# A change to a kernel

A Trainium2 kernel in raw Bass. Each change is traced through the code before it is run; then its result is given, and at the end why.

## The inputs

From the reference program:

~~~python
D_MODEL = 2048
BATCH = 1
SEQ = 256
DEPTH = 1
N_BRANCH = 4
BRANCH_WIDTH = D_MODEL // 4
LRU_WIDTH = BRANCH_WIDTH
LRU_BLOCKS = 8
LRU_BLOCK_DIM = LRU_WIDTH // LRU_BLOCKS
LRU_CONV = 4
LRU_C = 8.0
POOL_WIDTH = BRANCH_WIDTH
POOL_WINDOWS = (2, 4, 8, 16)
POOL_GROUPS = 4
POOL_GROUP_DIM = POOL_WIDTH // POOL_GROUPS
SCONV_WIDTH = BRANCH_WIDTH
SCONV_K = 3
ATTN_HEADS = 8
HEAD_DIM = BRANCH_WIDTH // ATTN_HEADS
ATTN_WIDTH = ATTN_HEADS * HEAD_DIM
Q_BLOCK = 128
D_FF = 4 * D_MODEL
EPS = 1e-6
IN_SIZES = (LRU_WIDTH, POOL_WIDTH, 3 * SCONV_WIDTH, 3 * ATTN_WIDTH, ATTN_HEADS, N_BRANCH * D_MODEL)
N_IN = sum(IN_SIZES)
HEAD_DIM_2 = 128
DIL_GROUPS = ((128, 1), (512, 4), (2048, 16))
HEADS_PER_DIL_GROUP = 4
N_HEADS_A = HEADS_PER_DIL_GROUP * len(DIL_GROUPS)
N_HEADS_B = 4
WIDTH_A = N_HEADS_A * HEAD_DIM_2
WIDTH_B = N_HEADS_B * HEAD_DIM_2
A_OUT = HEADS_PER_DIL_GROUP * HEAD_DIM_2
D_IN = 3 * WIDTH_A + 3 * WIDTH_B + 2 * D_MODEL
D_FF_2 = 5632
CONV_WIDTH = 3
def setup_inputs(seed=0):
    out = dict(first_inputs(seed))
    for name, value in second_inputs(seed + 1).items():
        if name != "x":
            out[name + "_2"] = value
    return out
def setup_inputs(seed=0):
    import zlib
    import numpy as np
    out = dict(_drawn_inputs(seed))
    spreads = {}
    factors = {'lru_br': 40.266, 'lru_bi': 28.859, 'q_norm_g': 4.137, 'k_norm_g': 4.253, 'conv_b_2': 8.0}
    for name, (base, spread) in spreads.items():
        noise = np.random.default_rng([zlib.crc32(name.encode()), seed]).standard_normal(out[name].shape)
        drawn = base * np.exp(spread * noise) if base else spread * noise
        out[name] = __import__('jax').numpy.asarray(drawn.astype(out[name].dtype))
    for name, factor in factors.items():
        out[name] = (out[name] * factor).astype(out[name].dtype)
    return out
~~~

## The kernel

This version passes the check below. Parts that the changes do not touch are left out, as marked.

~~~python
from contextlib import ExitStack
import numpy as np
import concourse.bass as bass
from concourse import mybir
F32 = mybir.dt.float32
F32R = mybir.dt.float32r
ACT = mybir.ActivationFunctionType
ALU = mybir.AluOpType
AX = mybir.AxisListType
P = 128
S = 256
D = 2048
KT = D // P
BW = 512
BT = BW // P
DFF = 8192
DFF2 = 5632
N_F = 4096
N_G = 4104
HEADS = 8
HD = 64
N_G2 = 6144
SLOTS = 4
GROUPS = 3
EPS = 1e-6
NEG = -1.0e30
RING = 4
LEAD = 3
TINY = 2.0 ** -116
HD2_SCALE = 128.0 ** -0.5
def param_columns():
    sizes = [("g_mix", 16), ("g_mlp", 16), ("g_mix_pre2", 16), ("g_mix_post2", 16), ("g_ffn_pre2", 16),
             ("g_ffn_post2", 16), ("lru_conv_w", 16), ("lru_conv_b", 4), ("lru_br", 4), ("lru_bi", 4),
             ("lru_lambda", 4), ("pool_scale", 4), ("sconv_w", 12), ("q_g", 1), ("k_g", 1), ("forget_b", 1),
             ("conv_w2", 3 * 88), ("conv_b2", 88)]
    at, cols = 0, {}
    for name, n in sizes:
        cols[name] = at
        at += n
    return cols, at
def slope(head):
    return float(np.float32(2.0) ** np.float32(-8.0 * (head + 1) / (SLOTS * GROUPS)))
def constants():
    p = np.arange(P)[:, None]
    f = np.arange(P)[None, :]
    ident = (p == f)
    ones = np.ones((P, P))
    common = np.concatenate([ident, ones], 1).astype(np.float32)
    same_head = (p // HD == f // HD)
    causal = np.where(f <= p, 0.0, NEG)
# ... lines 51 to 59 stand in the diff
        ok = (dist >= 0) & (dist % dil == 0) & (dist <= span)
        groups.append(np.where(ok, -dist, NEG))
    strict = p < f
    before01 = np.concatenate([strict, np.ones((P, P))], 1)
# ... lines 64 to 70 stand in the diff
        self.quarter, self.group, self.half = quarter, group, half
        self.piece0 = self.unit0 = self.bodies = self.copied0 = 0
        self.count0 = {}
ADDS = {
    "scaled": {"gate": [1, 1, 1, 1], "up": [1, 1], "upconv": [1, 1], "final": [1, 1]},
    "acted": {"up": [1, 1], "upconv": [1, 1], "final": [1, 1]},
    "conv_base": {"upconv": [1, 1]},
    "conv_tap": {"upconv": [2, 2]},
    "conv_done": {"upconv": [0, 1]},
    "merged": {"branch4s": [0, 0, 0, 1], "branch2s": [0, 1, 0, 1], "resid": [1, 1], "accsq": [1, 1, 1, 1]},
    "high_out": {"branch4s": [0, 0, 0, 1], "branch2s": [0, 1, 0, 1], "up": [1, 1], "resid": [1, 1],
                 "upconv": [0, 1]},
    "squared": {"resid": [1, 1], "mix": [1, 1], "accsq": [1, 1, 1, 1]},
    "sq_added": {"resid": [1, 1], "mix": [1, 1], "accsq": [1, 1, 1, 1]},
}
def folded(ph, j):
    return ph.kind.startswith("branch") or ph.kind == "ple" or last_direct(ph, j)
def last_direct(ph, j):
    return ph.name in ("w_out2_end", "ffn_down2_end") and j == ph.U - 1
def plan():
    ph = [Phase("proj", 2, 2, 4, name="proj_0"), Phase("proj", 8, 2, 4, name="proj_a"),
          Phase("proj", 6, 2, 4, name="proj_b")]
    for step, q in (("gates", 0), ("gates", 1), ("mix", 0), ("mix", 1),
                    ("gates", 2), ("mix", 2), ("gates", 3), ("mix", 3)):
        if step == "gates":
            ph.append(Phase("gate", 8, 2, 4, name=f"gates_a{q}", quarter=q))
        else:
            ph.append(Phase("branch4s" if q == 3 else "branch4", 8, 4, 1, name=f"mix_a{q}", quarter=q))
    ph.append(Phase("resid", 8, 2, 4, name="w_out"))
    for g in range(4):
        ph.append(Phase("up", 8, 2, 4, name=f"mlp_up{g}", group=g))
        ph.append(Phase("resid" if g == 3 else "accum", 8, 2, 4, name=f"mlp_down{g}", group=g))
    for h in range(2):
        ph.append(Phase("proj", 8, 2, 4, name=f"slots{h}", half=h))
        ph.append(Phase("proj", 1, 1, 4, name=f"slots{h}_end", half=h))
    ph.append(Phase("proj", 6, 2, 4, name="stick"))
    for h in range(2):
        ph.append(Phase("gate", 8, 4, 4, name=f"gates_b{h}", half=h))
        ph.append(Phase("branch2s" if h else "branch2", 8, 4, 1, name=f"mix_b{h}", half=h))
    ph.append(Phase("mix", 6, 2, 4, name="w_out2"))
    ph.append(Phase("mix", 2, 2, 4, name="w_out2_end"))
    ph.append(Phase("ple", 2, 2, 0, name="ple0", half=0))
    for g, n in enumerate((8, 8, 6)):
        ph.append(Phase("upconv", 2 * n, 2, 4, name=f"ffn_up{g}", group=g))
        if g == 2:
            ph.append(Phase("accsq", 4, 4, 3, name="ffn_down2", group=g))
# ... lines 117 to 147 left out
    return buf[:, bass.ds(at, n), :]
def tile(buf, at):
    return tiles(buf, at).rearrange("p o n -> p (o n)")
def flat3(buf, t):
    return buf[:, t:t + 3, :].rearrange("p o n -> p (o n)").rearrange("p (e n) -> p e n", e=2)
def zview(buf, t):
    return buf[:, t:t + 2, :].rearrange("p o n -> p (o n)")[:, 0:3 * P]
def build(nc, A, out):
    PH = plan()
    BY = {x.name: x for x in PH}
    COL, NPAR = param_columns()
    with ExitStack() as ctx:
        def sb(name, shape, dt=F32):
            return ctx.enter_context(nc.sbuf_tensor(name, shape, dt))
        def sem(name):
            return ctx.enter_context(nc.semaphore(name))
        raw = sb("raw", [P, RING, 4 * S])
        wh = sb("w_high", [P, RING, 4 * S], F32R)
        wl = sb("w_low", [P, RING, 4 * S], F32R)
        act_a = sb("act_a", [P, KT, 2 * S], F32R)
        act_b = sb("act_b", [P, KT, 2 * S], F32R)
        G = sb("gates", [P, 32, S])
        PJ = sb("proj", [P, 34, S])
        par = sb("params", [P, NPAR])
        common = sb("common", [P, 2 * P])
        cbuf = sb("small_ops", [P, 2192])
        bcopy = sb("bcopy", [P, 2, 2, S])
        summ = sb("summ", [P, 2, 2, S])
        sqt = sb("sqt", [P, 2, 2, S])
        sqacc = sb("sqacc", [P, 2, S])
        rstd = sb("rstd", [P, S])
        rms_buf = sb("rms", [P, S])
        stat = sb("stat", [P, 84])
        wf_s = sb("w_f_split", [P, 2, KT, HEADS], F32R)
        ps = ctx.enter_context(nc.psum_tensor("ps_gemm", [P, 2, 2, 2 * S], F32))
        pm = ctx.enter_context(nc.psum_tensor("ps_small", [P, 4, 2 * S], F32))
        ident, ones = common[:, 0:P], common[:, P:2 * P]
        wr_bd = cbuf[:, 0:512].rearrange("p (c n) -> p c n", c=4)
        wi_bd = cbuf[:, 512:1024].rearrange("p (c n) -> p c n", c=4)
        pool_w = cbuf[:, 1024:1536].rearrange("p (c n) -> p c n", c=4)
        w_f = cbuf[:, 1536:1664].rearrange("p (k n) -> p k n", k=KT)
        same_head = cbuf[:, 1664:1792]
        mask3 = cbuf[:, 1792:2176]
        inv16 = cbuf[:, 2176:2192]
        dist = cbuf[:, 0:768].rearrange("p (g n) -> p g n", g=GROUPS)
# ... lines 193 to 199 stand in the diff
        def pcol(name, i=0):
            c = COL[name]
            if isinstance(i, int):
                return par[:, c + i:c + i + 1]
            return par[:, bass.ds(i + c, 1)]
        MERGE_A = ["mix_a0", "mix_a1", "gates_a2", "mix_a2", "gates_a3"]
        MERGE_B = ["mix_b0", "gates_b1"]
        raw_full = [sem(f"raw_full{s}") for s in range(RING)]
        high_ready = sem("high_ready")
        split_done = sem("split_done")
        w_used = sem("w_used")
        b_copied = sem("b_copied")
        summed = sem("summed")
        epi_done = sem("epi_done")
        step = {k: sem(k) for k in ADDS}
# ... lines 215 to 222 stand in the diff
        sq0_ready, sq0_added, hi0, lo0 = sem("sq0_ready"), sem("sq0_added"), sem("hi0"), sem("lo0")
        acc_reset, ssq_ready, rms_ready, rstd_ready = (
            sem("acc_reset"), sem("ssq_ready"), sem("rms_ready"), sem("rstd_ready"))
        act_chain, dve_chain, pool_chain = sem("act_chain"), sem("dve_chain"), sem("pool_chain")
        chain = {"act": 0, "dve": 0, "pool": 0}
        act_gate, pool_gate = sem("act_gate"), sem("pool_gate")
        zeroed, bd_zeroed = sem("zeroed"), sem("bd_zeroed")
        y_high, y_done = sem("y_high"), sem("y_done")
        wf_high, wf_low = sem("wf_high"), sem("wf_low")
        f_logits, f_biased, f_log, cum_ready, cumt_ps, cumt_ready = (
            sem(n) for n in ("f_logits", "f_biased", "f_log", "cum_ready", "cumt_ps", "cumt_ready"))
        nscale_ready, sp_exp = sem("nscale_ready"), sem("sp_exp")
        lru_base, lru_u, lru_ps, lru_act, lru_pre, lru_sqrt, lru_h = (
            sem(n) for n in ("lru_base", "lru_u", "lru_ps", "lru_act", "lru_pre", "lru_sqrt", "lru_h"))
        win_ready, pooled, pool_ps, pool_y = (sem(n) for n in ("win_ready", "pooled", "pool_ps", "pool_y"))
        sc_z, sc_base, sc_y = sem("sc_z"), sem("sc_base"), sem("sc_y")
        at_sq, at_ssq, at_rms, at_qk, at_vps, at_v = (
            sem(n) for n in ("at_sq", "at_ssq", "at_rms", "at_qk", "at_vps", "at_v"))
        at_lg, at_max, at_exp, at_ri, at_p, at_pt, at_ptc, at_o = (
            sem(n) for n in ("at_lg", "at_max", "at_exp", "at_ri", "at_p", "at_pt", "at_ptc", "at_o"))
        b_q, b_vps, b_v, b_lg, b_max, b_exp, b_ri, b_p, b_pt, b_ptc, b_o = (
            sem("b_" + n) for n in ("q", "vps", "v", "lg", "max", "exp", "ri", "p", "pt", "ptc", "o"))
        s_q, s_vps, s_v = sem("s_q"), sem("s_vps"), sem("s_v")
        s_z, s_abs, s_ln, s_lnb, s_suf, s_logw, s_w, s_o = (
            sem("s_" + n) for n in ("z", "abs", "ln", "lnb", "suf", "logw", "w", "o"))
        m_high, m_low = sem("m_high"), sem("m_low")
        p_high, p_low, in_ple, ple_ps = sem("p_high"), sem("p_low"), sem("in_ple"), sem("ple_ps")
        pn_gain, pn_t, pn_r_dve, pn_r_pool, pn_high, pn_low, pn_sq, pn_added = (
            sem("pn_" + n) for n in ("gain", "t", "r_dve", "r_pool", "high", "low", "sq", "added"))
        def rows(w):
            return w.rearrange("(t p) n -> p t n", p=P)
        W = {k: rows(A[k]) for k in ("w_in", "w_branch", "w_out", "w_mlp_up", "w_mlp_down", "w_in_2",
                                     "w_branch_a_2", "w_branch_b_2", "w_out_2", "w_up_2", "w_down_2",
                                     "w_ple_in_2", "w_ple_gate_2")}
        x_v = rows(A["x_t"])
        p_v = rows(A["p_t"])
        out_v = rows(out)
        def source(ph, i, j, s):
            u = i * ph.U + j
            n, q = ph.name, ph.quarter
            k0 = 4 * s
            if n == "proj_0":
                w, c = "w_in", u * 256
            elif n == "proj_a":
                w, c = "w_in", u * 256 + 512
            elif n == "proj_b":
                w, c = "w_in", u * 256 + 2560
# ... lines 270 to 273 left out
            elif n.startswith("gates_b"):
                w, c = "w_in_2", i * D + (N_G2 + ph.half * 1024 + j * 256)
            elif n.startswith("gates_a"):
                w, c = "w_in", i * D + (N_G + q * 512 + j * 256)
            elif n.startswith("mix_b"):
                w, c = ("w_branch_a_2", "w_branch_b_2")[j % 2], i * 512 + (ph.half * 1024 + j // 2 * 256)
            elif n.startswith("mix_a"):
                w, c, k0 = "w_branch", i * 256 + q * 512, 4 * j
# ... lines 282 to 285 left out
            elif n.startswith("ffn_up"):
                w, c = "w_up_2", i * 256 + (j * DFF2 + ph.group * D)
            elif n.startswith("mlp_up"):
                w, c = "w_mlp_up", u * 256 + ph.group * D
# ... lines 290 to 328 left out
        def threaded(eng, pending, ph, piece, stages, started=0, once=None):
# ... lines 330 to 334 left out
            first = max(ahead - 1 if ph.ppu > 1 else ahead, started)
            for u in range(started, first):
# ... lines 337 to 339 left out
            for u in range(first, ahead):
# ... lines 341 to 438 left out
        def _(sp):
            sp.sem_inc(split_done, RING)
            ng = COL["g_mlp"]
            sp.dma_start(par[:, 0:ng], A["params"][:, 0:ng]).then_inc(in_gain, 16)
# ... lines 443 to 454 left out
            for s in range(1, 4):
                x_chunk(s + 1, 4 * s, 4)
                if s == 3:
                    sp.dma_start(common[:], A["common"]).then_inc(in_common, 16)
                    sp.dma_start(par[:, ng:NPAR], A["params"][:, ng:NPAR]).then_inc(in_par, 16)
# ... lines 460 to 478 left out
        def _(pe):
# ... lines 480 to 482 left out
            def piece(ph, x_in, need, i, j, s, need_tile=None):
# ... lines 484 to 489 left out
                for k in range(4):
# ... lines 491 to 493 left out
                    first = s == 0 and k == 0
                    final = s == ph.ppu - 1 and k == 3
                    for t in range(2):
                        o = k * S + t * P
                        if folded(ph, j):
                            nc.tensor.matmul(ps[:, g, t, 0:S], wh[:, at, o:o + P], high(x),
                                             start=first, stop=False, skip_group_check=True)
                            nc.tensor.matmul(ps[:, g, t, 0:S], wh[:, at, o:o + P], x[:, S:2 * S],
                                             start=False, stop=False, skip_group_check=True)
                        else:
                            nc.tensor.matmul(ps[:, g, t, :], wh[:, at, o:o + P], x,
                                             start=first, stop=False, skip_group_check=True)
# ... lines 506 to 576 left out
            pe.wait_ge(in_common, 16)
# ... lines 578 to 580 left out
            for k in range(KT):
                nc.tensor.matmul(pm[0:HEADS, 0, 0:S], wf_s[:, 0, k, :], act_a[:, k, 0:S], start=(k == 0), stop=False)
                nc.tensor.matmul(pm[0:HEADS, 0, 0:S], wf_s[:, 0, k, :], act_a[:, k, S:2 * S], start=False,
                                 stop=False)
                last = nc.tensor.matmul(pm[0:HEADS, 0, 0:S], wf_s[:, 1, k, :], act_a[:, k, 0:S], start=False,
                                        stop=(k == KT - 1))
            last.then_inc(f_logits, 1)
            fill = straight([(BY["proj_b"], from_buf(act_a), None), (BY["gates_a0"], from_buf(act_a), None),
                             (BY["gates_a1"], from_buf(act_a), None)])
            pe.wait_ge(in_c1, 21 * 16)
            for c in range(BT):
                take(fill, 3)
                pe.wait_ge(lru_u, 3 * (c + 1))
                if c:
                    pe.wait_ge(lru_act, c)
                nc.tensor.matmul(pm[:, 1, 0:S], wr_bd[:, c, :], tile(G, 16), start=True, stop=True)
                nc.tensor.matmul(pm[:, 1, S:2 * S], wi_bd[:, c, :], tile(G, 16), start=True,
                                 stop=True).then_inc(lru_ps, 1)
                pe.wait_ge(pooled, c + 1)
                if c:
                    pe.wait_ge(pool_y, c)
                nc.tensor.matmul(pm[:, 2, 0:S], pool_w[:, c, :], tile(G, 25), start=True,
                                 stop=True).then_inc(pool_ps, 1)
                if c == 0:
                    pe.wait_ge(cum_ready, 1)
                    for q in range(2):
                        last = nc.tensor.transpose(pm[:, 0, 256 + 8 * q:264 + 8 * q],
                                                   PJ[0:HEADS, 32, q * P:q * P + P], ident[0:HEADS, 0:HEADS])
                    last.then_inc(cumt_ps, 1)
                take(fill, 3)
            pe.wait_ge(cumt_ready, 1)
            for c in range(BT):
                take(fill, 2)
                pe.wait_ge(at_sq, c + 1)
                if c:
                    pe.wait_ge(y_high, 12 + c)
                nc.tensor.matmul(pm[:, 0, :], same_head, G[:, 16:18, :].rearrange("p o n -> p (o n)"),
                                 start=True, stop=True).then_inc(at_ssq, 1)
                if c:
                    pe.wait_ge(at_max, c)
                else:
                    pe.wait_ge(lru_act, BT)
                for q in range(2):
                    last = nc.tensor.transpose(pm[:, 1, q * P:q * P + P], PJ[:, 28 + c, q * P:q * P + P], ident)
                last.then_inc(at_vps, 1)
                take(fill, 6)
                pe.wait_ge(at_qk, c + 1)
                pe.wait_ge(at_v, c + 1)
# ... lines 629 to 643 stand in the diff
                                            stop=True)
                last.then_inc(at_lg, 1)
                take(fill, 5 if c + 1 < BT else 4)
                pe.wait_ge(at_p, c + 1)
                for e in range(2):
                    for b in range(3):
                        last = nc.tensor.transpose(pm[:, 2 + e, b * P:b * P + P],
                                                   flat3(G, 26)[:, e, b * P:b * P + P], ident)
                last.then_inc(at_pt, 1)
                take(fill, 3 if c + 1 < BT else 2)
                pe.wait_ge(at_ptc, c + 1)
                for e in range(2):
                    qk = slice(HD * e, HD * e + HD)
                    pt = flat3(G, 29)[:, e]
                    nc.tensor.matmul(pm[qk, 0, 0:P], G[:, 22, qk], pt[:, 0:P], start=True, stop=True)
                    nc.tensor.matmul(pm[qk, 0, P:S], G[:, 22, qk], pt[:, P:2 * P], start=True, stop=False)
                    last = nc.tensor.matmul(pm[qk, 0, P:S], G[:, 22, P + HD * e:P + HD * e + HD], pt[:, 2 * P:3 * P],
                                            start=False, stop=True)
                last.then_inc(at_o, 1)
            take(fill)
            for q in range(4):
                if q > 1:
                    units(BY[f"gates_a{q}"], from_buf(act_a))
                def need_y(i, j, s):
                    pe.wait_ge(y_done, 16)
                units(BY[f"mix_a{q}"], lambda i, j, k: act_b[:, 4 * j + k, :], need_y)
            def after_phase(name, extra=None):
                src = BY[name]
                def need(i, j, s):
                    done = (src.unit0 + min(src.units, 2 * (s + 1))) if src.kind != "upconv" else (
                        src.unit0 + min(src.units, 4 * (s + 1)))
                    if extra:
                        extra(s)
                    pe.wait_ge(epi_done, done + 2)
                return need
            def need_m(i, j, s):
                if s < 3:
                    pe.wait_ge(m_low, 4 * (s + 1))
                else:
                    pe.wait_ge(epi_done, BY["mix_a3"].unit0 + 8 + 2)
            units(BY["w_out"], from_buf(act_a), need_m)
            for g in range(4):
                if g == 0:
                    units(BY["mlp_up0"], from_buf(act_b), after_phase("w_out"),
                          lambda: ssq(1, sq_added, BY["w_out"].count0["sq_added"] + 8 + 2))
# ... lines 689 to 694 left out
            pe.wait_ge(in_c2, 16)
# ... lines 696 to 779 left out
            def need_pn(first):
                def need(s, j, k):
                    pe.wait_ge(pn_low, first + 4 * s + k + 1)
# ... lines 783 to 800 left out
        def _(act):
            def link(ins):
                chain["act"] += 1
                ins.then_inc(act_chain, 1)
                act.wait_ge(act_chain, chain["act"])
# ... lines 806 to 817 left out
            def epilogue(ph, i, j):
# ... lines 819 to 840 left out
                elif k == "resid":
# ... lines 842 to 905 left out
            def rms(n):
# ... lines 907 to 909 left out
                nc.scalar.activation(rms_t, pm[:, 3, 0:S], ACT.Sqrt, scale=1.0 / D, bias=eps_t).then_inc(rms_ready, 1)
# ... lines 911 to 927 left out
            act.wait_ge(in_par, 16)
# ... lines 929 to 935 left out
            act.wait_ge(in_wf, 16)
            nc.scalar.copy(wf_s[:, 0], w_f).then_inc(wf_high, 1)
# ... lines 938 to 941 left out
            link(nc.scalar.activation(stat[:, 0:4], lam, ACT.Abs))
            link(nc.scalar.activation(stat[:, 4:8], stat[:, 0:4], ACT.Exp, scale=-1.0))
            nc.scalar.activation(stat[:, 8:12], stat[:, 4:8], ACT.Ln, bias=1.0).then_inc(sp_exp, 1)
            act.wait_ge(f_biased, 1)
            link(nc.scalar.activation(G[0:HEADS, 30, :], PJ[0:HEADS, 32, :], ACT.Abs))
            link(nc.scalar.activation(G[0:HEADS, 30, :], G[0:HEADS, 30, :], ACT.Exp, scale=-1.0))
            nc.scalar.activation(G[0:HEADS, 30, :], G[0:HEADS, 30, :], ACT.Ln, bias=1.0).then_inc(f_log, 1)
            act.wait_ge(nscale_ready, 1)
            for c in range(BT):
# ... lines 951 to 954 left out
                act.wait_ge(sc_z, c + 1)
# ... lines 956 to 958 left out
                act.wait_ge(lru_ps, c + 1)
# ... lines 960 to 980 left out
            for c in range(BT):
# ... lines 982 to 993 left out
                act.wait_ge(at_max, c + 1)
# ... lines 995 to 1007 left out
                take(fill, 8 if c + 1 < BT else 6)
                act.wait_ge(at_o, c + 1)
                link(nc.scalar.copy(G[:, 23, :], pm[:, 0, 0:S]))
# ... lines 1011 to 1048 left out
            for half in range(2):
                f = ((7, 11), (5, 6))[half]
                for e in range(2):
# ... lines 1052 to 1062 left out
                    link(nc.scalar.copy(PJ[:, 25, :], pm[:, 3, 0:S]))
                    nc.scalar.copy(act_a[:, h, 0:S], PJ[:, 25, :]).then_inc(y_high, 1)
            take(fill, 2)
            for h in range(SLOTS):
# ... lines 1067 to 1069 left out
                link(nc.scalar.activation(l3, z3, ACT.Abs))
                link(nc.scalar.activation(l3, l3, ACT.Exp, scale=-1.0))
# ... lines 1072 to 1078 left out
                link(nc.scalar.copy(PJ[:, 28, :], pm[:, 2, 0:S]))
# ... lines 1080 to 1083 left out
            def ple_high(half, before):
                act.wait_ge(in_p, 16)
# ... lines 1086 to 1141 left out
        def _(dve):
            def link(ins):
                chain["dve"] += 1
                ins.then_inc(dve_chain, 1)
                dve.wait_ge(dve_chain, chain["dve"])
# ... lines 1147 to 1156 left out
            def epilogue(ph, i, j):
# ... lines 1158 to 1188 left out
                if k in ("proj", "gate", "up", "upconv"):
                    dve.wait_ge(summed, n + 1 + 2)
                    r2 = rstd[:].unsqueeze(1).to_broadcast([P, 2, S])
# ... lines 1192 to 1199 left out
                if k == "resid":
# ... lines 1201 to 1301 left out
            dve.wait_ge(in_par, 16)
# ... lines 1303 to 1309 left out
            nc.vector.tensor_tensor(wf_s[:, 1], w_f, wf_s[:, 0].bitcast(F32), ALU.subtract).then_inc(wf_low, 1)
# ... lines 1311 to 1314 left out
            dve.wait_ge(in_c1, 21 * 16)
            link(nc.vector.memset(onesrow, 1.0))
            lam = par[:, COL["lru_lambda"]:COL["lru_lambda"] + 4]
            link(nc.vector.tensor_scalar(stat[:, 16:20], lam, -1.0, 0.0, ALU.mult, ALU.max))
            dve.wait_ge(sp_exp, 1)
            link(nc.vector.tensor_tensor(stat[:, 16:20], stat[:, 16:20], stat[:, 8:12], ALU.add))
# ... lines 1321 to 1323 left out
            link(nc.vector.tensor_tensor(PJ[0:HEADS, 32, :], pm[0:HEADS, 0, 0:S], rstd[0:HEADS, :], ALU.mult))
            nc.vector.tensor_scalar(PJ[0:HEADS, 32, :], PJ[0:HEADS, 32, :], par[0:HEADS, COL["forget_b"]:COL["forget_b"] + 1],
                                    None, ALU.add).then_inc(f_biased, 1)
            dve.wait_ge(f_log, 1)
            link(nc.vector.scalar_tensor_tensor(out=G[0:HEADS, 31, :], in0=PJ[0:HEADS, 32, :], scalar=0.0,
                                                in1=G[0:HEADS, 30, :], op0=ALU.min, op1=ALU.subtract))
            link(nc.vector.tensor_tensor_scan(PJ[0:HEADS, 32, :], G[0:HEADS, 12, :], G[0:HEADS, 31, :], 0.0,
                                              ALU.mult, ALU.add))
            nc.vector.tensor_scalar(PJ[0:HEADS, 33, :], PJ[0:HEADS, 32, :], -1.0, None, ALU.mult).then_inc(cum_ready, 1)
            for c in range(BT):
# ... lines 1334 to 1336 left out
                link(nc.vector.tensor_tensor(tile(G, 27), PJ[:, 12 + c, :], PJ[:, 16 + c, :], ALU.mult))
                dve.sem_inc(sc_z, 1)
# ... lines 1339 to 1352 left out
                link(nc.vector.scalar_tensor_tensor(out=pw, in0=src, scalar=1.0 / win, in1=xp, op0=ALU.mult,
                                                    op1=ALU.subtract))
                link(nc.vector.tensor_tensor(stat[:, 44:44 + win], src[:, 0:win], inv16[:, 0:win], ALU.mult))
                nc.vector.tensor_tensor(pw[:, 0:win], stat[:, 44:44 + win], xp[:, 0:win],
                                        ALU.subtract).then_inc(pooled, 1)
                take(fill, 1)
                y = tile(G, 28)
                z = tile(G, 27)
                dve.wait_ge(sc_base, c + 1)
                for tap in (1, 0):
                    sh = 2 - tap
                    link(nc.vector.scalar_tensor_tensor(out=y[:, sh:S], in0=z[:, 0:S - sh],
                                                        scalar=pcol("sconv_w", 4 * tap + c), in1=y[:, sh:S],
                                                        op0=ALU.mult, op1=ALU.add))
                nc.vector.tensor_tensor(y, y, PJ[:, 8 + c, :], ALU.mult).then_inc(sc_y, 1)
                take(fill, 1)
                dve.wait_ge(lru_pre, c + 1)
                v = tile(G, 21)
                link(nc.vector.tensor_tensor(v, tile(G, 19), tile(G, 19), ALU.mult))
                link(nc.vector.scalar_tensor_tensor(out=v, in0=v, scalar=1.0, in1=tile(G, 20), op0=ALU.add,
                                                    op1=ALU.mult))
                nc.vector.tensor_scalar(v, v, -1.0, TINY, ALU.mult, ALU.max).then_inc(lru_sqrt, 1)
                link(nc.vector.tensor_tensor(tile(G, 18), tile(G, 18), u, ALU.mult))
                take(fill, 1)
                dve.wait_ge(lru_sqrt, 2 * c + 2)
                link(nc.vector.tensor_tensor(v, v, tile(G, 18), ALU.mult))
                nc.vector.tensor_tensor_scan(tile(G, 22), tile(G, 19), v, 0.0, ALU.mult,
                                             ALU.add).then_inc(lru_h, 1)
                take(fill, 2)
                if c == 0:
                    dve.wait_ge(cumt_ps, 1)
                    nc.vector.tensor_copy(stat[:, 66:82], pm[:, 0, 256:272]).then_inc(cumt_ready, 1)
                for b, src in ((0, 22), (1, 26), (2, 28)):
                    dve.wait_ge(y_high, 3 * c + b + 1)
                    low(act_b[:, 4 * b + c:4 * b + c + 1, :], G[:, src:src + 1, :], y_done)
            dve.wait_ge(cumt_ready, 1)
            for c in range(BT):
                dve.wait_ge(y_done, 12 + c)
                take(fill, 2)
                dve.wait_ge(at_vps, c + 1)
                nc.vector.tensor_copy(G[:, 22, :], pm[:, 1, 0:S]).then_inc(at_v, 1)
                dve.wait_ge(at_rms, c + 1)
                rr = G[:, 18:20, :].rearrange("p o n -> p (o n)")
                link(nc.vector.reciprocal(rr, rr))
                nc.vector.scalar_tensor_tensor(out=G[:, 20, :], in0=PJ[:, 20 + c, :], scalar=stat[:, 20:21],
                                               in1=G[:, 18, :], op0=ALU.mult, op1=ALU.mult)
                nc.vector.scalar_tensor_tensor(out=G[:, 21, :], in0=PJ[:, 24 + c, :], scalar=pcol("k_g"),
                                               in1=G[:, 19, :], op0=ALU.mult, op1=ALU.mult).then_inc(at_qk, 1)
# ... lines 1401 to 1408 stand in the diff
                                                   scalar=stat[:, 66 + h:67 + h], in1=mn[:, e, 0:P],
                                                   op0=ALU.add, op1=ALU.add)
                    last = nc.vector.scalar_tensor_tensor(out=sv[:, e, P:3 * P], in0=pm[:, 2 + e, P:3 * P],
                                                          scalar=stat[:, 74 + h:75 + h], in1=mn[:, e, P:3 * P],
                                                          op0=ALU.add, op1=ALU.add)
                link(last)
                nc.vector.reduce_max(stat[:, 32:34], sv[:, :, 0:P], AX.X)
                link(nc.vector.reduce_max(stat[:, 34:36], sv[:, :, P:3 * P], AX.X))
                nc.vector.tensor_scalar(stat[:, 36:40], stat[:, 32:36], -1.0, None, ALU.mult).then_inc(at_max, 1)
                dve.wait_ge(at_exp, c + 1)
                nc.vector.reciprocal(stat[:, 60:64], stat[:, 40:44]).then_inc(at_ri, 1)
                take(fill, 5 if c + 1 < BT else 4)
                dve.wait_ge(at_pt, c + 1)
                nc.vector.tensor_copy(pt, pm[:, 2:4, 0:3 * P]).then_inc(at_ptc, 1)
                take(fill, 3 if c + 1 < BT else 2)
                dve.wait_ge(y_high, 12 + c + 1)
                low(act_b[:, 12 + c:13 + c, :], G[:, 23:24, :], y_done)
            take(fill)
            pend = ended.pop()
            def merge_phases(names, pend, buf, first, n):
                pend = phases(names, pend, LEAD)
                def merged_low():
                    for t in range(n):
                        dve.wait_ge(m_high, first + t + 1)
                        low(buf[:, t:t + 1, :], PJ[:, 16 + t:17 + t, :], m_low)
                return one(pend, BY[names[-1].replace("gates", "mix")], False, merged_low)
            pend = merge_phases(MERGE_A, pend, act_a, 0, 12)
            pend = phases(["w_out"], pend)
            pieces(BY["mlp_up0"], 0, 0)
            pend()
            pend = skip_first(BY["mlp_up0"], lambda: recip(1))
            pend = phases(["mlp_down0", "mlp_up1", "mlp_down1", "mlp_up2", "mlp_down2", "mlp_up3", "mlp_down3"], pend)
            pieces(BY["slots0"], 0, 0)
            pend()
            pend = skip_first(BY["slots0"], lambda: recip(2))
            pend = phases(["slots0_end"], pend)
            dve.wait_ge(in_c2, 16)
            ended = []
            fill = fed(pend, [BY[x] for x in ("slots1", "slots1_end", "stick", "gates_b0")], piece, epilogue, ended,
                       BY["mix_b0"])
            take(fill, 4)
            for half in range(2):
                f = ((4, 3, 7, 4), (3, 2, 4, 2))[half]
                dve.wait_ge(epi_done, BY[f"slots{half}_end"].unit0 + 1 + 2)
                for e in range(2):
                    h = 2 * half + e
# ... lines 1455 to 1471 left out
                    link(last)
                    nc.vector.tensor_reduce(stat[:, 32:33], probs(0), AX.XY, ALU.max)
                    link(nc.vector.tensor_reduce(stat[:, 33:34], probs(1), AX.XY, ALU.max))
# ... lines 1475 to 1492 left out
            for h in range(SLOTS):
# ... lines 1494 to 1499 left out
                link(nc.vector.scalar_tensor_tensor(out=l3, in0=z3, scalar=0.0, in1=l3, op0=ALU.max, op1=ALU.add))
# ... lines 1501 to 1505 left out
                link(nc.vector.tensor_tensor(z3, z3, l3, ALU.add))
                nc.vector.tensor_tensor(z3[:, 0:S], z3[:, 0:S], before_neg, ALU.add)
                link(nc.vector.tensor_tensor(z3[:, S:3 * P], z3[:, S:3 * P], before_neg[:, 0:P], ALU.add))
# ... lines 1509 to 1527 left out
            def post_norm(n, half, gain):
                r2 = rstd[:].unsqueeze(1).to_broadcast([P, 2, S])
# ... lines 1530 to 1567 left out
                if gain:
                    dve.wait_ge(pn_sq, 4)
                    link(nc.vector.tensor_tensor(G[:, 24:28, :], G[:, 24:28, :], G[:, 28:32, :], ALU.add))
# ... lines 1571 to 1593 left out
        def _(pool):
            def link(ins):
                chain["pool"] += 1
                ins.then_inc(pool_chain, 1)
                pool.wait_ge(pool_chain, chain["pool"])
# ... lines 1599 to 1603 left out
            def epilogue(ph, i, j):
# ... lines 1605 to 1616 left out
                elif k == "resid":
# ... lines 1618 to 1649 left out
                    pool.wait_ge(sq_added, v + 1)
                    add_square(g, squared, v, sq_added)
                elif k == "final":
                    pool.wait_ge(scaled, after("scaled", ph, i, j))
                    d = tiles(PJ, t0, 2)
                    pool.wait_ge(epi_done, n + 2)
                    apart()
                    nc.gpsimd.tensor_tensor(d, d, s2, ALU.add).then_inc(epi_done, 1)
            def run(name):
                ph = BY[name]
                def body(i):
                    for j in range(ph.U):
                        epilogue(ph, i, j)
                over(pool, body, 0, ph.bodies)
            def reset(n):
                if n:
                    pool.wait_ge(ssq_ready, n)
                nc.gpsimd.memset(sqacc[:], 0.0).then_inc(acc_reset, 1)
                pool.wait_ge(acc_reset, n + 1)
            pool.sem_inc(sq_added, 2)
            reset(0)
            for b in range(8):
                if b:
                    pool.wait_ge(sq0_added, b)
                pool.wait_ge(sq0_ready, b // 2 + 1)
                nc.gpsimd.tensor_tensor(sqacc[:], sqacc[:], tiles(G, 16 + 2 * b, 2), ALU.add).then_inc(sq0_added, 1)
            nc.gpsimd.memset(cbuf[:, 0:1024], 0.0).then_inc(bd_zeroed, 1)
            pool.wait_ge(bd_zeroed, 1)
            pool.dma_start(w_f, rows(A["w_in"])[:, :, N_F:N_F + HEADS]).then_inc(in_wf, 16)
            pool.dma_start(cbuf[:, 1664:2192], A["first"]).then_inc(in_c1, 16)
            for c in range(BT):
                pool.dma_start(pool_w[:, c, :], A["pool_w"][c]).then_inc(in_c1, 16)
                for e in range(2):
                    hs = slice(HD * e, HD * e + HD)
                    pool.dma_start(wr_bd[hs, c, hs], A["lru_wr"][2 * c + e]).then_inc(in_c1, 16)
                    pool.dma_start(wi_bd[hs, c, hs], A["lru_wi"][2 * c + e]).then_inc(in_c1, 16)
            pool.wait_ge(epi_done, BY["proj_b"].unit0 + 2)
            for c in range(BT):
                if c:
                    pool.wait_ge(pooled, c)
                src = PJ[:, 4 + c, :]
                for m in range(c + 1):
                    sh = 1 << m
                    dst = tile(G, 23 + m % 2)
                    nc.gpsimd.tensor_copy(dst[:, 0:sh], src[:, 0:sh])
# ... lines 1695 to 1702 stand in the diff
                run(f"mix_a{q}")
                if q == 1:
                    pool.wait_ge(epi_done, BY["mix_a1"].unit0 + 8 + 2)
                    pool.dma_start(resid, x_v).then_inc(in_resid, 16)
            reset(1)
            pool.wait_ge(in_resid, 16)
            run("w_out")
            reset(2)
            for g in range(4):
                run(f"mlp_down{g}")
            pool.wait_ge(y_done, 24)
            pool.dma_start(PJ[:, 32:34, :], p_v).then_inc(in_p, 16)
            for half in range(2):
                run(f"mix_b{half}")
            def load_ple(half):
                w = A["w_ple_in_2"].rearrange("(k p) n -> p k n", p=P)
                pool.dma_start(ple_raw.rearrange("p (k n) -> p k n", k=2),
                               w[:, :, 1024 * half:1024 * half + 1024]).then_inc(in_ple, 16)
            pool.wait_ge(epi_done, BY["mix_b1"].unit0 + 8 + 2)
            load_ple(0)
            reset(3)
            run("w_out2")
            run("w_out2_end")
            def add(b, half):
                pool.wait_ge(pn_t, 8 * half + b + 1)
                d = PJ[:, 2 * b:2 * b + 2, :]
                nc.gpsimd.tensor_tensor(d, d, G[:, 16 + 2 * b:18 + 2 * b, :], ALU.add).then_inc(pn_r_pool, 1)
            add(1, 0)
            add(2, 0)
            pool.wait_ge(ssq_ready, 4)
            pool.wait_ge(pn_sq, 1)
            nc.gpsimd.tensor_tensor(sqacc[:], G[:, 16:18, :], G[:, 18:20, :], ALU.add).then_inc(acc_reset, 1)
            add(4, 0)
            add(5, 0)
            pool.wait_ge(pn_sq, 2)
            pool.wait_ge(acc_reset, 5)
            link(nc.gpsimd.tensor_tensor(sqacc[:], sqacc[:], G[:, 20:22, :], ALU.add))
            add(7, 0)
            nc.gpsimd.tensor_tensor(sqacc[:], sqacc[:], G[:, 22:24, :], ALU.add).then_inc(pn_added, 1)
            reset(5)
            load_ple(1)
            run("ffn_down1")
            run("ffn_down2")
            run("ffn_down2_end")
            for b in ADD_POOL:
                add(b, 1)
            run("ple_gate")
def kernel(**inputs):
    import concourse.bacc as _bacc
    from concourse.bass_utils import run_bass_kernel_spmd as _run
    a = {k: np.asarray(v) for k, v in inputs.items()}
    cols, npar = param_columns()
    def columns(v):
        v = v.reshape(-1, v.shape[-1] // P, P)
        return v.transpose(2, 0, 1).reshape(P, -1)
    fb = np.zeros((P, 1), np.float32)
    fb[0:HEADS, 0] = a["forget_b"][0]
    params = np.concatenate(
        [columns(a[k]) for k in ("norm_mix_g", "norm_mlp_g", "g_mix_pre_2", "g_mix_post_2", "g_ffn_pre_2",
                                 "g_ffn_post_2")]
        + [columns(a["lru_conv_w"][0]), columns(a["lru_conv_b"]), columns(a["lru_br"]), columns(a["lru_bi"]),
# ... lines 1764 to 1773 stand in the diff
              "w_down_2", "w_ple_in_2", "w_ple_gate_2"):
        arrays[k] = a[k][0]
    arrays = {k: np.ascontiguousarray(v) for k, v in arrays.items()}
    nc = _bacc.Bacc("TRN2", target_bir_lowering=False, num_devices=1)
    A = {k: nc.dram_tensor("in_" + k, v.shape, F32, kind="ExternalInput").ap() for k, v in arrays.items()}
    out = nc.dram_tensor("out_t", (D, S), F32, kind="ExternalOutput").ap()
    build(nc, A, out)
    r = _run(nc, [{"in_" + k: v for k, v in arrays.items()}], core_ids=[0])
    return np.ascontiguousarray(np.asarray(r.results[0]["out_t"]).T)[None]
~~~

## The check

Each version is built for the chip and then run in the instruction-level simulator with its race detector on. The run must end, and the outputs must be finite and agree with the reference within bounds. A version can fail by a data race, a semaphore race, a deadlock, NaN or inf, wrong values, a read of memory that it has not written, or a refusal by the build. The simulator fills memory that was never written with NaN and refuses most reads of bytes that still belong to an earlier tile. The race detector takes semaphore waits and drains, with what follows from them, as order. Queue order serves between TensorE's matmuls and transposes, except in the row-tile case below; on another engine it does not order a compute instruction's write after an earlier compute instruction's read, whatever the distance. It also counts as data races, when nothing orders them, two engines on one PSUM bank and 32-partition quadrant, reads included; two matmuls from different row tiles of one tiling mode into one bank and quadrant; and two Pool instructions in which different Q7 cores both read or both write the same 16 partitions, the cores being counted from each operand's start partition. A wait on an engine's compute instruction covers its earlier compute instructions. Most reads of SBUF or PSUM bytes last written under another tensor's name are refused, padding included.

## Change 1, to the kernel above

~~~diff
--- before.py
+++ after.py
@@ -51,9 +51,6 @@
     mask3 = np.concatenate([causal, np.zeros((P, P)), causal], 1)
     inv = np.broadcast_to(1.0 / (np.arange(16) + 1.0), (P, 16))
     first = np.concatenate([same_head, mask3, inv], 1).astype(np.float32)
-    sel = np.zeros((HEADS, HEADS, P), np.float32)
-    for h in range(HEADS):
-        sel[h, h] = 1.0
     dist = (P + p) - np.arange(2 * P)[None, :]
     groups = []
     for span, dil in ((128, 1), (512, 4), (2048, 16)):
@@ -64,7 +61,7 @@
     before_neg = np.where(before01 > 0, 0.0, NEG)
     later = (p > f)
     second = np.concatenate(groups + [before01, before_neg, later], 1).astype(np.float32)
-    return common, first, sel.reshape(HEADS, HEADS * P), second
+    return common, first, second
 class Phase:
     def __init__(self, kind, units, U, ppu, name, quarter=0, group=0, half=0):
         self.kind, self.units, self.U, self.ppu, self.name = kind, units, U, ppu, name
@@ -193,7 +190,6 @@
         before01 = cbuf[:, 768:1024]
         before_neg = cbuf[:, 1024:1280]
         later = cbuf[:, 1280:1408]
-        sel_t = cbuf[0:HEADS, 0:1024].rearrange("p (h n) -> p h n", h=HEADS)
         onesrow = G[:, 12, :]
         resid = PJ[:, 0:KT, :]
         merged_m = PJ[:, KT:2 * KT, :]
@@ -215,8 +211,8 @@
         scaled, acted, conv_base = step["scaled"], step["acted"], step["conv_base"]
         conv_tap, conv_done = step["conv_tap"], step["conv_done"]
         merged, high_out, squared, sq_added = step["merged"], step["high_out"], step["squared"], step["sq_added"]
-        in_par, in_common, in_c1, in_wf, in_sel, in_c2, in_p, in_resid = (
-            sem("in_" + n) for n in ("params", "common", "consts1", "w_f", "selectors", "consts2", "p", "resid"))
+        in_par, in_common, in_c1, in_wf, in_cum, in_c2, in_p, in_resid = (
+            sem("in_" + n) for n in ("params", "common", "consts1", "w_f", "cumulated", "consts2", "p", "resid"))
         in_x = [sem(f"in_x{b}") for b in range(5)]
         in_gain = sem("in_gain")
         stored = sem("stored")
@@ -629,15 +625,9 @@
                 if c:
                     pe.wait_ge(at_ptc, c)
                 else:
-                    pe.wait_ge(in_sel, 16)
                     pe.wait_ge(pool_y, BT)
                     pe.wait_ge(rms_ready, 1)
                 for e in range(2):
-                    h = 2 * c + e
-                    nc.tensor.matmul(pm[:, 1 - e, 0:P], sel_t[:, h, :], PJ[0:HEADS, 33, 0:P],
-                                     start=True, stop=True)
-                    nc.tensor.matmul(pm[:, 1 - e, P:3 * P], sel_t[:, h, :], PJ[0:HEADS, 33, :],
-                                     start=True, stop=True)
                     qk = slice(HD * e, HD * e + HD)
                     nc.tensor.matmul(pm[:, 2 + e, 0:P], G[qk, 20, 0:P], G[qk, 21, 0:P], start=True, stop=True)
                     last = nc.tensor.matmul(pm[:, 2 + e, P:3 * P], G[qk, 20, P:S], G[qk, 21, :], start=True,
@@ -1401,8 +1391,12 @@
                 take(fill, 6)
                 mn, sv, pt = flat3(G, 23), flat3(G, 26), flat3(G, 29)
                 dve.wait_ge(at_lg, c + 1)
-                nc.vector.tensor_tensor(mn[:, 0], pm[:, 1, 0:3 * P], mask3, ALU.add)
-                link(nc.vector.tensor_tensor(mn[:, 1], pm[:, 0, 0:3 * P], mask3, ALU.add))
+                dve.wait_ge(in_cum, 2 * 16 * (c + 1))
+                for e in range(2):
+                    row = PJ[:, 16 + 2 * (c % 2) + e, :]
+                    nc.vector.tensor_tensor(mn[:, e, 0:P], row[:, 0:P], mask3[:, 0:P], ALU.add)
+                    last = nc.vector.tensor_tensor(mn[:, e, P:3 * P], row, mask3[:, P:3 * P], ALU.add)
+                link(last)
                 for e in range(2):
                     h = 2 * c + e
                     nc.vector.scalar_tensor_tensor(out=sv[:, e, 0:P], in0=pm[:, 2 + e, 0:P],
@@ -1695,8 +1689,15 @@
                     link(nc.gpsimd.tensor_tensor(dst[:, sh:S], src[:, sh:S], src[:, 0:S - sh], ALU.add))
                     src = dst
                 pool.sem_inc(win_ready, 1)
-            pool.wait_ge(lru_ps, BT)
-            pool.dma_start(cbuf[0:HEADS, 0:1024], A["sel"]).then_inc(in_sel, 16)
+            pool.wait_ge(cum_ready, 1)
+            pool.wait_ge(sc_z, BT)
+            for c in range(BT):
+                if c >= 2:
+                    pool.wait_ge(at_max, c - 1)
+                for e in range(2):
+                    h = 2 * c + e
+                    pool.dma_start(PJ[:, 16 + 2 * (c % 2) + e, :],
+                                   PJ[h:h + 1, 33, :].to_broadcast([P, S])).then_inc(in_cum, 16)
             pool.wait_ge(y_done, 16)
             pool.dma_start(cbuf[:, 0:1408], A["second"]).then_inc(in_c2, 16)
             for q in range(4):
@@ -1764,10 +1765,10 @@
            columns(a["lru_lambda"]), columns(a["pool_scale"]), columns(a["sconv_w"][0]),
            np.concatenate([a["q_norm_g"], a["q_norm_g"]], 1).T, np.concatenate([a["k_norm_g"], a["k_norm_g"]], 1).T,
            fb, columns(a["conv_w_2"][0]), columns(a["conv_b_2"])], 1)
-    common, first, sel, second = constants()
+    common, first, second = constants()
     arrays = {
         "x_t": a["x"][0].T, "p_t": a["p_2"][0, 0].T, "params": params, "common": common, "first": first,
-        "sel": sel, "second": second, "w_in": a["w_in"][0], "w_branch": a["w_branch"][0].reshape(D, D),
+        "second": second, "w_in": a["w_in"][0], "w_branch": a["w_branch"][0].reshape(D, D),
         "lru_wr": a["lru_wr"][0], "lru_wi": a["lru_wi"][0], "pool_w": a["pool_w"][0],
     }
     for k in ("w_out", "w_mlp_up", "w_mlp_down", "w_in_2", "w_branch_a_2", "w_branch_b_2", "w_out_2", "w_up_2",
~~~

### Trace

**Step 1. Hunks in order.**
- `constants()` drops `sel` and its return value.
- `build` drops `sel_t` over `cbuf[0:HEADS, 0:1024]`.
- Semaphore `in_sel` becomes `in_cum`.
- PE, attention loop: the `wait_ge(in_sel, 16)` goes, and so do the four selector matmuls per head pair into `pm[:, 1]` and `pm[:, 0]`.
- DVE: `mn` is now formed from `PJ[:, 16 + 2 * (c % 2) + e, :]` plus `mask3`, after `wait_ge(in_cum, 32 * (c + 1))`.
- Pool: the wait on `lru_ps` and the `sel` load go. Waits on `cum_ready`, `sc_z` and `at_max` come in, with eight broadcast DMAs from `PJ[h:h+1, 33, :]` that increment `in_cum`.
- Host: `sel` leaves the unpacking and `arrays`.

**Step 2. Host, constants, names.** `constants()` returns three values and the call unpacks three. No printed line reads `A["sel"]`, `sel_t` or `in_sel` any more. This closes on the text.

**Step 3. Does the new arithmetic equal the old?** The old matmul put row h of `PJ[0:HEADS, 33]` on all 128 partitions: keys 0..127 in columns 0:128 and keys 0..255 in 128:384. The new code adds `row[:, 0:P]` to `mask3[:, 0:P]`, and all 256 columns of `row` to `mask3[:, P:3 * P]`. For c=0 h is 0 and 1; for c=3 it is 6 and 7. Head and columns agree. Both inputs start at partition 0 in SBUF, so the differing-quadrant hazard for Vector inputs does not arise. `link(last)` waits for the fourth add, and a wait on an engine's compute instruction covers its earlier compute instructions, so the later reads of `mn` are ordered.

**Step 4. Is the DMA source written before it is read?** Row 33 of partitions 0..7 is written by the `tensor_scalar(PJ[0:HEADS, 33, :], ..., -1.0, ...)` that carries `cum_ready`. Pool waits `cum_ready` at 1 first. h never exceeds 7. The later overwrite, `pool.dma_start(PJ[:, 32:34, :], p_v)`, follows `y_done` at 24, and DVE only reaches its last attention `y_done` after its final `in_cum` wait of 128, which is the sum of all eight DMAs. That last total is unambiguous.

The source has partition step 0 and count 128. The Trainium skill's DMA page allows a source to repeat as a broadcast, and the destination names each element once. Both sides are F32, on the Pool queue. Whether the builder's `to_broadcast` accepts the partition axis is not printed.

**Step 5. Are `PJ` tiles 16..19 free as destinations?** The projections fill 32 tiles. In the first loop DVE reads tiles 16..19 as `PJ[:, 16 + c, :]` in the product into `tile(G, 27)`. That product is linked before `dve.sem_inc(sc_z, 1)`. Pool waits `sc_z` at 4, so all four reads are complete, and the projection writes lie behind them. Attention reads tiles 20+c, 24+c and 28+c: ranges 20..23, 24..27, 28..31. No overlap. `merged_m` is `PJ[:, 16:32]`, which the mix epilogues write later; Pool's `run("mix_a0")` is behind `y_done` 16, and DVE's merge comes after its own attention loop. That closes.

**Step 6. Slot reuse.** c=2 overwrites tiles 16 and 17 after `at_max` at 1; c=3 overwrites 18 and 19 after `at_max` at 2. `at_max` comes after the linked adds of the same trip, so the reads are finished. The write-after-read direction holds.

**Step 7. Can Pool's new waits lock up?** Pool needs `cum_ready` and four `sc_z`, all from DVE's work before its attention loop. DVE trip 0 then needs the c=0 DMAs, which need nothing from attention. Trip 2's DMAs need `at_max` at 1, from trip 0. Pool stood at `y_done` 16 during attention before as well, so the printed lines show no cycle.

**Step 8. Removed PE block.** Banks 0 and 1 lose two writers and their DVE readers. Writes to banks 2 and 3 keep `at_ptc` or `pool_y`. `at_lg` still sits on the last score matmul. The wait on `lru_ps` guarded the `sel` load into `cbuf[0:8, 0:1024]`, which is gone; the `second` load into that range follows `y_done` 16, which follows `lru_h`, itself behind the ScalarE wait on `lru_ps`. No hole here.

**Step 9. Does `in_cum >= 32` name the right DMAs?** On Pool, by hand:
- c=0: no `at_max` wait, issue D0 (tile 16) and D1 (tile 17), 16 each.
- c=1: `if c >= 2` is false, so D2 (tile 18) and D3 (tile 19) follow at once, 16 each, on the same `in_cum`.
- c=2: wait `at_max` 1, issue D4 and D5.
- c=3: wait `at_max` 2, issue D6 and D7.

When DVE reaches `dve.wait_ge(in_cum, 32)`, four DMAs worth 64 may be in flight. Pool does not wait on any completion between them. The Trainium skill's DMA page states that DMAs on one queue or engine do not complete in order, that the +1 writes come from engines finishing independently, and that two in-flight DMAs sharing one semaphore let a wait pass before the earlier has landed. So 32 can be shares from all four, while tile 16 or 17 is incomplete.

Could something else order D0 and D1 before the read? DVE's other wait there, `at_lg`, comes from PE, which no longer waits on any of these loads. Nothing else in the printed lines waits on them.

**Step 10. Later trips.** At c=1 the wait is 64. `at_max` 1 has been posted at the end of trip 0, so D4 and D5 may be in flight beside D2 and D3: up to 96 in all. The same ambiguity holds. At c=2 the wait of 96 meets up to 128, because D6 and D7 start after `at_max` 2. Only c=3's 128 equals the full sum. Elsewhere, the loads that share `in_c1` are waited at their full total, `21 * 16`, and `raw_full` has one semaphore per ring slot.

**Step 11. Weighing.** Three of the four `in_cum` waits can be met by different increments. This is structural and does not depend on timing. The consequent unordered read of tiles 16 and 17 while D0 or D1 still writes is the data race behind it. The ambiguous wait precedes that read, so the semaphore race is expected first, the data race second. A refusal of the partition broadcast is a smaller possibility. The forecast is a semaphore race on `in_cum`.

Verdict before the run: it fails with a semaphore race (chance of passing: 10 in 100).

### Result

The version was refused by the build.

~~~text
ValueError: Cannot broadcast partition dimension for SBTensorHandle or PSumTensorHandle
  line 1781, in kernel: build(nc, A, out)
  line 1587, in build: @block.gpsimd
  line 1700, in _: PJ[h:h + 1, 33, :].to_broadcast([P, S])).then_inc(in_cum, 16)
~~~

## Trying a fix

The build refuses `PJ[h:h + 1, 33, :].to_broadcast([P, S])` at line 1700: the source is an SBUF tensor with one partition, and the call stretches that partition dimension to 128, which the message forbids. Step 4 left this point open; change 1 introduced the call. No other printed broadcast stretches the partition axis: those of `rstd` stretch a middle one. A repair must fill 128 partitions through plain slices. Two copies can put a head pair's rows on partition 0; seven doublings, 1 to 64 source partitions, fill the rest. Each doubling reads what earlier DMAs wrote, so Pool must wait for their full count. A wait at each trip's end also removes the shared-count fault of steps 9 and 10. DVE must then wait for nine DMAs per trip.

~~~diff
--- before.py
+++ after.py
@@ -1392,5 +1392,5 @@
                 mn, sv, pt = flat3(G, 23), flat3(G, 26), flat3(G, 29)
                 dve.wait_ge(at_lg, c + 1)
-                dve.wait_ge(in_cum, 2 * 16 * (c + 1))
+                dve.wait_ge(in_cum, 9 * 16 * (c + 1))
                 for e in range(2):
                     row = PJ[:, 16 + 2 * (c % 2) + e, :]
@@ -1695,8 +1695,13 @@
                 if c >= 2:
                     pool.wait_ge(at_max, c - 1)
+                b = 16 + 2 * (c % 2)
                 for e in range(2):
                     h = 2 * c + e
-                    pool.dma_start(PJ[:, 16 + 2 * (c % 2) + e, :],
-                                   PJ[h:h + 1, 33, :].to_broadcast([P, S])).then_inc(in_cum, 16)
+                    pool.dma_start(PJ[0:1, b + e, :], PJ[h:h + 1, 33, :]).then_inc(in_cum, 16)
+                for m in range(7):
+                    n = 1 << m
+                    pool.wait_ge(in_cum, 16 * (9 * c + m + 2))
+                    pool.dma_start(PJ[n:2 * n, b:b + 2, :], PJ[0:n, b:b + 2, :]).then_inc(in_cum, 16)
+                pool.wait_ge(in_cum, 9 * 16 * (c + 1))
             pool.wait_ge(y_done, 16)
             pool.dma_start(cbuf[:, 0:1408], A["second"]).then_inc(in_c2, 16)
~~~

Every source and destination is now a plain slice of equal shape. Trip c ends at 144 * (c + 1), and Pool issues nothing further before that count, so the DVE waits are unambiguous. Each doubling writes partitions disjoint from those it reads, after a full wait. Reuse of tiles stays behind `at_max`, and no new wait depends on later DVE work. The remaining risk is an ordering against a left-out user of tiles 16 to 19, which looks small. Chance of passing: 85 in 100.

The patched version passed the check.

The run confirms that plain slices build and that nine DMAs per trip, each stage waited in full, pass the detector; the patched version was not run on a chip. The patch cures the fault and keeps the DMA route. Pool's wait at the end of each trip also holds trip 1's copies behind trip 0's, so their overlap is given up, and 8 DMAs become 36. No run tested the end-of-trip wait alone. The try's "A repair must fill 128 partitions through plain slices" says too much: the old code's selector matmuls fill them too, without such a broadcast.

## Why change 1 failed

The deciding rule comes from the message: the builder broadcasts no partition dimension of a tensor in SBUF or PSUM. That the Trainium skill's DMA page lets a source repeat does not make this way of writing the repeat available. The old code made the same broadcast on the TensorEngine, with `sel_t[:, h, :]` against `PJ[0:HEADS, 33, :]`, and needed no such operand.

The trace in hindsight. Step 4 met the line and left it: "Whether the builder's `to_broadcast` accepts the partition axis is not printed." Its sentence that the source "has partition step 0 and count 128" is false, since the builder never made such an operand. The printed code showed a difference to weigh: `rstd[:].unsqueeze(1).to_broadcast([P, 2, S])` stretches a free dimension of an SBUF tensor, while the new call stretches dim 0, the partition.

Step 11 then ranked the refusal below the race as a smaller possibility. A refusal, where it comes, precedes every race, since no program is run.

The race of Steps 9 and 10 was not run. By the Trainium skill's DMA page on two DMAs in flight that share a semaphore, it looks real: the later increments are ordered neither after DVE's wait nor after the increments that it counts. The patched version does not have it. Pool waits for 144 after trip 0 and issues trip 1's copies only then, and the same holds at 288 and 432.

Step 10 also placed `at_max` "at the end of trip 0"; it is posted before the `at_exp` wait.

To carry over. When a change adds a `to_broadcast`, whatever instruction takes it, check which memory its tensor lies in and which dimension is stretched: this builder refuses the partition dimension of an SBUF or PSUM tensor, and the patched version fills the partitions by copies between plain slices, each stage waiting for the full count of the one before.
